# A change to a kernel

A Trainium2 kernel in raw Bass for eight cores. Each change is traced through the code before it is run; then its result is given, and at the end why.

## The inputs

From the reference program:

~~~python
D_MODEL = 1024
BATCH = 8
SEQ = 2048
DEPTH = 1
DEC_BATCH = 128
DEC_SEQ = 4
CONV_DIM = D_MODEL
CONV_WIDTH = 31
SSM_EXPAND = 2
SSM_DIM = SSM_EXPAND * D_MODEL
SSM_HEAD_DIM = 64
SSM_HEADS = SSM_DIM // SSM_HEAD_DIM
SSM_GROUPS = 8
SSM_STATE = 128
SSM_CONV_WIDTH = 4
SSM_CHUNK = 128
SSM_XBC = SSM_DIM + 2 * SSM_GROUPS * SSM_STATE
IN_SIZES = (CONV_DIM, CONV_DIM, CONV_DIM, SSM_DIM, SSM_XBC, SSM_HEADS, D_MODEL, D_MODEL)
IN_PROJ_DIM = 3 * CONV_DIM + SSM_DIM + SSM_XBC + SSM_HEADS + 2 * D_MODEL
EPS = 1e-6
def setup_inputs(seed: int = 0) -> dict:
    key = jax.random.key(seed)
    ks = jax.random.split(key, 26)
    f32 = jnp.float32
    def nrm(k, shape, s):
        return jax.random.normal(k, shape, f32) * s
    dt0 = jnp.exp(jax.random.uniform(ks[19], (DEPTH, SSM_HEADS), f32,
                                     minval=math.log(1e-3), maxval=math.log(1e-1)))
    return {
        'x_prompt': nrm(ks[0], (BATCH, SEQ, D_MODEL), 1.0),
        'x_sample': nrm(ks[1], (DEC_BATCH, DEC_SEQ, D_MODEL), 1.0),
        'c_prompt': nrm(ks[2], (BATCH, D_MODEL), 1.0),
        'c_sample': nrm(ks[3], (DEC_BATCH, D_MODEL), 1.0),
        'state_conf_conv': nrm(ks[4], (DEPTH, DEC_BATCH, CONV_WIDTH - 1, CONV_DIM), 1.0),
        'state_ssm_conv': nrm(ks[5], (DEPTH, DEC_BATCH, SSM_CONV_WIDTH - 1, SSM_XBC), 1.0),
        'state_ssm': nrm(ks[6], (DEPTH, DEC_BATCH, SSM_HEADS, SSM_HEAD_DIM, SSM_STATE), 0.1),
        'w_ada': nrm(ks[7], (DEPTH, D_MODEL, 3 * D_MODEL), 0.1 * D_MODEL ** -0.5),
        'b_ada': nrm(ks[8], (DEPTH, 3 * D_MODEL), 0.01),
        'g_pre': 1.0 + nrm(ks[9], (DEPTH, D_MODEL), 0.01),
        'g_post': 1.0 + nrm(ks[10], (DEPTH, D_MODEL), 0.01),
        'w_in': nrm(ks[11], (DEPTH, D_MODEL, IN_PROJ_DIM), D_MODEL ** -0.5),
        'conf_dw_w': nrm(ks[12], (DEPTH, CONV_WIDTH, CONV_DIM), CONV_WIDTH ** -0.5),
        'conf_dw_b': nrm(ks[13], (DEPTH, CONV_DIM), 0.01),
        'conf_ln_g': 1.0 + nrm(ks[14], (DEPTH, CONV_DIM), 0.01),
        'conf_ln_b': nrm(ks[15], (DEPTH, CONV_DIM), 0.01),
        'w_conf_out': nrm(ks[16], (DEPTH, CONV_DIM, D_MODEL), CONV_DIM ** -0.5),
        'ssm_dw_w': nrm(ks[17], (DEPTH, SSM_CONV_WIDTH, SSM_XBC), SSM_CONV_WIDTH ** -0.5),
        'ssm_dw_b': nrm(ks[18], (DEPTH, SSM_XBC), 0.01),
        'ssm_dt_bias': dt0 + jnp.log(-jnp.expm1(-dt0)),
        'ssm_a_log': jnp.log(jax.random.uniform(ks[20], (DEPTH, SSM_HEADS), f32, minval=1.0, maxval=16.0)),
        'ssm_d': 1.0 + nrm(ks[21], (DEPTH, SSM_HEADS), 0.01),
        'ssm_norm_g': 1.0 + nrm(ks[22], (DEPTH, SSM_DIM), 0.01),
        'w_ssm_out': nrm(ks[23], (DEPTH, SSM_DIM, D_MODEL), SSM_DIM ** -0.5),
        'w_o': nrm(ks[24], (DEPTH, D_MODEL, D_MODEL), D_MODEL ** -0.5),
    }
~~~

## The kernel

This version passes the check below. Parts that the changes do not touch are left out, as marked.

~~~python
import contextlib
import numpy as np
import concourse.bass as bass
import concourse.mybir as mybir
from concourse.bass_utils import run_bass_kernel_spmd
F32 = mybir.dt.float32
BF16 = mybir.dt.bfloat16
AF = mybir.ActivationFunctionType
ALU = mybir.AluOpType
D = 1024
NCORE = 8
SEQ = 2048
NT = SEQ + 64
NB = 4
EPS = 1e-6
OFF_VAL, OFF_GLU, OFF_GATE, OFF_Z, OFF_XS, OFF_B, OFF_C, OFF_DT, OFF_MC, OFF_MS = (
    0, 1024, 2048, 3072, 5120, 7168, 8192, 9216, 9248, 10272)
PC_SDW, PC_GPRE, PC_GPOST, PC_BADA, PC_LNG, PC_LNB, PC_SDWB, PC_NG = (0, 128, 136, 144, 168, 176, 184, 216)
K_ID, K_TRI, K_SUT, K_PRM, K_DTB, K_A, K_D, K_CT, K_BD, K_SAME, K_SEQ, K_N = (
# ... lines 20 to 23 left out
    def up(self, *key):
        self.n += self.step
        self.at[key] = self.n
        return self.sem, self.step
# ... lines 28 to 38 left out
def v3(ap, a):
    return ap.rearrange("p (a b) -> p a b", a=a)
# ... lines 41 to 52 left out
def build_pass(known):
# ... lines 54 to 56 left out
    def tally(name, step=1):
        t = Tally(stack.enter_context(nc.semaphore(name)), step, None if known is None else known[name])
        tallies[name] = t
        return t
    def ring(name, n):
        return [tally("%s%d" % (name, i), 16) for i in range(n)]
    def din(name, shape):
        return nc.dram_tensor(name, list(shape), F32, kind="ExternalInput").ap()
    def dout(name, shape):
        return nc.dram_tensor(name, list(shape), F32, kind="ExternalOutput").ap()
    xp = din("xp", [SEQ, D])
    xs_in = din("xs", [64, D])
# ... lines 69 to 71 left out
    w_ada = din("w_ada", [12, 128, 8, 256])
    ka = din("ka", [128, 384])
    w_vg = din("w_vg", [2, 128, 8192])
    w_gt = din("w_gt", [8, 128, 1024])
# ... lines 76 to 96 left out
    def sb(name, shape, dtype, place):
        n = 1
        for d_ in shape[1:]:
            n *= d_
        off = (place[0] + 31) // 32 * 32
        place[0] = off + n * (4 if dtype == F32 else 2)
        assert place[0] <= 229344, (name, place[0])
        return nc.alloc_sbuf_tensor_at(name, list(shape), dtype, offset=off)[:]
    ps = [stack.enter_context(nc.psum_tensor("ps%d" % i, [128, 512], F32))[:] for i in range(8)]
    def psb(i):
        return ps[i].bitcast(BF16)
    r0 = [16512]
    KF = sb("KF", [128, K_N], F32, r0)
    KB = sb("KB", [128, 1408], BF16, r0)
    identb, trib, bmk = KB[:, 0:128], KB[:, 128:256], s16(KB[:, 256:1280])
    negm = KB[:, 1280:1408]
    dth = sb("dth", [128, 16, 32], BF16, r0)
    dtl = sb("dtl", [128, 16, 32], BF16, r0)
    onesb = sb("onesb", [128, 128], BF16, r0)
    modT = sb("modT", [128, 24, 17], F32, r0)
    G_all = sb("G_all", [128, 8, 17], F32, r0)
    wdt = sb("wdt", [128, 8, 32], BF16, r0)
    epsb = sb("epsb", [128, 1], F32, r0)
    ssx = sb("ssx", [128, 3, 4], F32, r0)
    ssd = sb("ssd", [128, 4, 5], F32, r0)
    dts = sb("dts", [64, 6, 32], F32, r0)
    xtail = sb("xtail", [128, 8, 4, 3], F32, r0)
    yns0 = (r0[0] + 31) // 32 * 32
    yn_s = sb("yn_s", [128, 16, 64], BF16, r0)
    hT = sb("hT", [128, 8, NT], BF16, r0)
    v = sb("v", [128, 8, NT], BF16, r0)
    v0 = r0[0] - 8 * NT * 2
    RB0 = r0[0]
# ... lines 130 to 134 left out
    prm = KF[:, K_PRM:K_PRM + 232]
    dtb_bc, a_bc, D_fm = KF[:, K_DTB:K_DTB + 32], KF[:, K_A:K_A + 32], KF[:, K_D:K_D + 16]
    scT = v3(KF[:, K_CT:K_CT + 136], 8)
    bdtri, samem, seqm = KF[0:64, K_BD:K_BD + 64], KF[0:64, K_SAME:K_SAME + 64], KF[0:64, K_SEQ:K_SEQ + 16]
    dtv, ecv, cdv, dendv, ncum = (dt_all[:, i] for i in range(5))
    dt_s, dta_s, e_s, dend_s, dtm_s, dtn_s = (dts[:, i] for i in range(6))
# ... lines 141 to 153 stand in the diff
    ust = [sb("ust%d" % i, [128, 512], BF16, pa1) for i in range(4)]
# ... lines 155 to 161 stand in the diff
    assert pa1[0] <= x0 + 164 * 512
# ... lines 163 to 169 stand in the diff
    sil = [sb("sil%d" % i, [128, 4, 128], F32, pa2) for i in range(3)]
# ... lines 171 to 230 left out
    junk = sb("junk", [128, 512], BF16, pd)
# ... lines 232 to 239 stand in the diff
    xtail_out, conf_out, yn_in = tally("xtail_out", 16), tally("conf_out", 16), tally("yn_in", 16)
    xs_in_ = tally("xs_in", 16)
    xo_in, y_out = ring("xo_in", 4), ring("y_out", 4)
    SRC = {"wg": w_wg, "c1": w_c1, "c2": w_c2, "wo": w_wo}
    COLS = {"wg": 6144, "c1": 2048, "c2": 3072, "wo": 4096}
    def slot(kind, i):
        return (i + 1) % 2 if kind == "wg" else i % 2
    def wtile(kind, i):
        return rb[slot(kind, i)][:, 0:COLS[kind]]
# ... lines 249 to 255 stand in the diff
    for j in range(16):
        ORDER += [("tp", 16 + j)] + [("gt", 6 + i) for i in range(9 * j // 16, 9 * (j + 1) // 16)]
    ORDER += [("gt", j) for j in range(15, 25)] + [("stat", 0)] + [("gt", j) for j in range(25, 30)]
    for j in range(34):
        ORDER += [("ln", j)] + ([("gt", 30 + j)] if j < 10 else [])
# ... lines 261 to 263 left out
    def seq_at(s):
        return 64 + (s + 1 if s < 8 else s + 2), 4 * (s % 8)
# ... lines 266 to 317 left out
    with nc.Block() as block:
        @block.tensor
        def _(e):
# ... lines 321 to 334 stand in the diff
                for dc in (range(16) if part == 0 else range(16, 24)):
                    ins = e.transpose(ps[7][:, dc * 17:dc * 17 + 17], modR[:, dc * 128:(dc + 1) * 128], identf[0:17, 0:17])
                ins.then_inc(*pe_done.up("turn", part))
            def pro(k):
                if k < NB:
                    e.wait_ge(*dve_done["xn", k, 3])
                    for q in range(4):
                        r = 4 * k + q
                        if r >= 3:
                            e.wait_ge(*act_done["hT", r - 3])
# ... lines 345 to 351 stand in the diff
                    e.wait_ge(*act_done["hT", 14])
                    for kc in range(8):
                        ins = e.transpose(psb(5)[:, kc * 64:(kc + 1) * 64], xns[:, kc * 128:(kc + 1) * 128], identb[0:64, 0:64])
                    ins.then_inc(*pe_done.up("xt", k, 0))
            def vg(n):
                h, i = tile(n)
                a, np_ = rows(i)
                if h == 0:
                    e.wait_ge(*(act_done["hT", i // 4 * 4 + 3] if i < 16 else dve_done["hTs"]))
                if n in (0, 17):
                    e.wait_ge(*vg_in[h].total())
# ... lines 363 to 368 left out
                ins.then_inc(*pe_done.up("vg", n))
            def dt_proj():
                for i in range(16):
                    for kc in range(8):
                        e.matmul(ps[5][:, i * 32:(i + 1) * 32], lhsT=hT[:, kc, i * 128:(i + 1) * 128], rhs=wdt[:, kc, :],
                                 start=(kc == 0), stop=(kc == 7))
                for kc in range(8):
                    ins = e.matmul(ps[6][0:64, 0:32], lhsT=hT[:, kc, SEQ:NT], rhs=wdt[:, kc, :], start=(kc == 0), stop=(kc == 7))
                ins.then_inc(*pe_done.up("dt"))
            def cums():
                e.wait_ge(*dve_done["dtl"])
                e.wait_ge(*dve_done["modT", 1])
# ... lines 381 to 384 left out
                e.matmul(ps[6][0:64, 64:96], lhsT=samem, rhs=dta_s, start=True, stop=True).then_inc(*pe_done.up("cq"))
            def toep(z):
# ... lines 387 to 390 left out
                for j in range(8):
                    G = a + j
                    n = 22 * h + G // 6
                    if G % 6 == 0:
                        if n >= 3:
                            e.wait_ge(*dve_done["tv", n - 3])
# ... lines 397 to 404 stand in the diff
                            pe_done.also("tp", z)
                    elif j == 7:
                        ins.then_inc(*pe_done.up("tp", z))
            def gate(m):
# ... lines 409 to 420 stand in the diff
            def stat():
# ... lines 422 to 427 left out
                ins.then_inc(*pe_done.up("stat"))
# ... lines 429 to 434 stand in the diff
                if i < 16:
                    for q in range(4):
                        ins = e.transpose(bank.rearrange("p (c q t) -> p q c t", c=4, q=4)[:, q], Y4[:, h, 4 * i + q, :], identf)
# ... lines 438 to 442 left out
                ins.then_inc(*pe_done.up("ln", n))
# ... lines 444 to 447 left out
            turn(0)
            pro(0)
            for k in range(4):
# ... lines 451 to 466 stand in the diff
                    toep(n)
                elif kind == "gt":
                    gate(n)
                elif kind == "stat":
# ... lines 471 to 668 left out
            for i in range(17):
# ... lines 670 to 672 left out
                np_ = 128 if i < 16 else 64
                for half in range(2):
                    for kc in range(8):
                        ins = e.matmul(ps[2 * (i % 4) + half][0:np_, :], lhsT=merged[:, kc, i * 128:i * 128 + np_],
                                       rhs=v3(wtile("wo", half), 8)[:, kc, :], start=(kc == 0), stop=(kc == 7))
                ins.then_inc(*pe_done.up("o", i))
        @block.scalar
        def _(e):
            e.wait_ge(*kf_in["kf"])
# ... lines 682 to 699 stand in the diff
                    e.wait_ge(*pe_done["xt", k, q])
                    for kc in (2 * q, 2 * q + 1):
                        ins = e.activation(out=hT[:, kc, blk(k)], in_=psb(4 + r % 3)[:, (kc % 2) * 512:(kc % 2) * 512 + 512], func=AF.Identity,
                                           bias=modT[:, kc, 0:1], scale=G_all[:, kc, 0:1])
                    ins.then_inc(*act_done.up("hT", r))
            def glu(n):
                np_ = rows(tile(n)[1])[1]
                e.wait_ge(*pe_done["vg", n])
                if n >= 2:
                    e.wait_ge(*dve_done["u", n - 2])
                e.activation(out=sgl[n % 2][0:np_, :], in_=ps[2 * (n % 2) + 1][0:np_, :], func=AF.Sigmoid).then_inc(*act_done.up("sgl", n))
# ... lines 711 to 721 stand in the diff
                e.wait_ge(*pe_done["gt", m])
                e.activation(out=v[:, GO[c], blk(k)], in_=ps[m % 4][:, 0:wid(k)], func=AF.Silu).then_inc(*act_done.up("gt", m))
            def ln(n):
                h, i = 1 - n // 17, n % 17
                e.wait_ge(*pe_done["ln", n])
                if n >= 3:
                    e.wait_ge(*dve_done["vt", n - 3])
                for c in range(4):
                    cc = 4 * h + c
# ... lines 731 to 734 left out
                    ins = e.activation(out=dst, in_=src, func=AF.Silu, bias=prm[:, PC_LNB + cc:PC_LNB + cc + 1],
                                       scale=prm[:, PC_LNG + cc:PC_LNG + cc + 1])
                ins.then_inc(*act_done.up("sil", n))
            def row(r):
                e.wait_ge(*pe_done["ada", 2 * r + 1])
                e.activation(out=modR[:, 512 * r:512 * r + 512], in_=ps[r if r < 4 else 7][0:17, :], func=AF.Copy).then_inc(*act_done.up("mr", r))
            row(0)
            row(1)
            row(2)
            row(3)
            pro(0)
            for k in range(4):
# ... lines 747 to 763 stand in the diff
                elif kind == "cq":
                    e.wait_ge(*pe_done["cq"])
                    e.activation(out=ecv, in_=v3(ps[5], 16), func=AF.Exp)
                    e.activation(out=cdv, in_=v3(ps[7], 16), func=AF.Exp)
                    e.activation(out=e_s, in_=ps[6][0:64, 32:64], func=AF.Exp).then_inc(*act_done.up("ec"))
                    e.wait_ge(*dve_done["dendd"])
# ... lines 770 to 777 stand in the diff
                    e.wait_ge(*dve_done["var"])
                    e.activation(out=mst[:, 1, :], in_=mst[:, 2, :], func=AF.Ln, bias=epsb).then_inc(*act_done.up("lnv"))
                    e.wait_ge(*act_done["lnv"])
                    e.activation(out=mst[:, 1, :], in_=mst[:, 1, :], func=AF.Exp, scale=-0.5).then_inc(*act_done.up("rstdv"))
# ... lines 782 to 784 left out
            def item(k, u, j):
# ... lines 786 to 788 left out
                if k == "p":
# ... lines 790 to 793 left out
                    e.activation(out=xpad[u % 2][:, j, 3:515], in_=bank, func=AF.Copy).then_inc(*act_done.up("ev", "p", u, j))
                elif k == "c":
# ... lines 796 to 798 left out
                    e.activation(out=xact[u % 2][:, j, :], in_=bank, func=AF.Silu, bias=prm[:, col:col + 1]).then_inc(
# ... lines 800 to 804 left out
            def decay(u, c):
# ... lines 806 to 810 left out
                for h in range(4):
                    ins = e.activation(out=Et[c % 2][:, h, :], in_=ps[5 + c % 2][:, h * 128:(h + 1) * 128], func=AF.Exp,
                                       bias=ncum[:, 4 * s + c, 4 * g + h:4 * g + h + 1])
# ... lines 814 to 876 left out
            for n in range(-1, 33):
                for s in range(8):
# ... lines 879 to 896 left out
                    if n + 1 < 32 and s == 5:
                        e.wait_ge(*pe_done["ptb", n + 1])
                        e.activation(out=Btok[(n + 1) % 2], in_=v3(psb(4)[:, 0:512], 4), func=AF.Copy).then_inc(*act_done.up("Btok", n + 1))
                    if 0 <= n < 32 and (n % 4, s) in STEP_AT:
                        step(n // 4, *STEP_AT[n % 4, s])
            for m in range(80):
                if m == 45:
# ... lines 904 to 906 left out
                    for half in range(2):
                        e.wait_ge(*pe_done["gg", 2 + half])
                        e.activation(out=GGs[:, half * 512:half * 512 + 512], in_=ps[(7, 2)[half]][0:64, :], func=AF.Copy).then_inc(
# ... lines 910 to 917 left out
            for i in range(17):
                np_ = 128 if i < 16 else 64
# ... lines 920 to 924 left out
                for half in range(2):
                    if i or half:
                        e.wait_ge(*act_done["osq", i if half else i - 1, 1 - half])
                    e.activation(out=junk[0:np_, :], in_=ps[2 * (i % 4) + half][0:np_, :], func=AF.Square,
                                 accum_out=ssd[0:np_, i % 4, half:half + 1]).then_inc(*act_done.up("osq", i, half))
                e.wait_ge(*dve_done["oss", i])
                e.activation(out=ssd[0:np_, i % 4, 3:4], in_=ssd[0:np_, i % 4, 2:3], func=AF.Ln, bias=epsb[0:np_, :], scale=1.0 / D).then_inc(
                    *act_done.up("oln", i))
                e.wait_ge(*act_done["oln", i])
                e.activation(out=ssd[0:np_, i % 4, 4:5], in_=ssd[0:np_, i % 4, 3:4], func=AF.Exp, scale=-0.5).then_inc(*act_done.up("ors", i))
        @block.vector
        def _(e):
            g4 = lambda ap: ap.rearrange("p a (b c) -> p a b c", b=16)
            e.wait_ge(*act_done["a_bc"])
            e.tensor_scalar(out=a_bc, in0=a_bc, scalar1=-1.0, scalar2=None, op0=ALU.mult).then_inc(*dve_done.up("a_bc"))
# ... lines 940 to 964 stand in the diff
                    e.wait_ge(*dve_done["st4"])
                    e.tensor_tensor(out=g4(hT[:, :, SEQ:NT]), in0=g4(st4), in1=modT[:, 0:8, 1:17].unsqueeze(3).broadcast_to([128, 8, 16, 4]),
                                    op=ALU.add).then_inc(*dve_done.up("hTs"))
            def glu(n):
                h, i = tile(n)
                np_ = rows(i)[1]
# ... lines 971 to 980 left out
                e.tensor_tensor(out=ust[n % 4][0:np_, :], in0=t[0:np_, :], in1=val[0:np_, :], op=ALU.mult).then_inc(*dve_done.up("u", n))
# ... lines 982 to 992 stand in the diff
                w = min(6, 128 - a)
                e.wait_ge(*pe_done["tb", n])
                if n == 0:
                    e.wait_ge(*ka_in["ka"])
# ... lines 997 to 999 left out
                e.tensor_tensor(out=Y4[:, h, :, a:a + w], in0=ps[4 + n % 3][:, 0:82 * w].rearrange("p (g b) -> p b g", g=w),
                                in1=cvb[:, h:h + 1, a:a + w].broadcast_to([128, 82, w]), op=ALU.add).then_inc(*dve_done.up("tv", n))
            def moments(h, b0, b1):
                e.wait_ge(*dve_done["tv", 22 * h + 21])
                for b in range(b0, b1):
                    ins = e.bn_stats(out=bst[h][:, b, :], in_=Y4[:, h, b, :])
                if b1 == 82:
                    ins.then_inc(*dve_done.up("bn", h))
# ... lines 1008 to 1014 stand in the diff
            def gated(n):
# ... lines 1016 to 1018 left out
                e.wait_ge(*act_done["gt", 19 if h else 39])
# ... lines 1020 to 1022 left out
            e.wait_ge(*pe_done["turn", 0])
            e.tensor_tensor(out=modT[:, 0:16, :], in0=v3(ps[7][:, 0:272], 16), in1=prm[:, PC_BADA:PC_BADA + 16].unsqueeze(2).broadcast_to([128, 16, 17]),
                            op=ALU.add).then_inc(*dve_done.up("modT", 0))
            e.wait_ge(*dve_done["modT", 0])
            e.scalar_tensor_tensor(out=G_all, in0=modT[:, 8:16, :], scalar=1.0,
                                   in1=prm[:, PC_GPRE:PC_GPRE + 8].unsqueeze(2).broadcast_to([128, 8, 17]),
                                   op0=ALU.add, op1=ALU.mult).then_inc(*dve_done.up("G_all"))
            for k in range(4):
                pro(k + 1)
# ... lines 1032 to 1041 stand in the diff
            e.wait_ge(*dve_done["dtp"])
# ... lines 1043 to 1046 left out
            e.scalar_tensor_tensor(out=dt_s, in0=dtm_s, scalar=0.0, in1=dt_s, op0=ALU.max, op1=ALU.add).then_inc(*dve_done.up("dt"))
            e.wait_ge(*dve_done["dt"])
            e.tensor_tensor(out=dtav, in0=dtv, in1=a_bc.unsqueeze(1).broadcast_to([128, 16, 32]), op=ALU.mult)
            e.tensor_tensor(out=dta_s, in0=dt_s, in1=a_bc[0:64, :], op=ALU.mult).then_inc(*dve_done.up("dta"))
            e.wait_ge(*dve_done["dta"])
            e.tensor_copy(out=dth, in_=dtav).then_inc(*dve_done.up("dth"))
# ... lines 1053 to 1063 stand in the diff
                    e.tensor_copy(out=dtm_s, in_=ps[6][0:64, 32:64]).then_inc(*dve_done.up("ncum"))
                    e.wait_ge(*dve_done["ncum"])
# ... lines 1066 to 1073 stand in the diff
                        moments(1, 0, 82)
# ... lines 1075 to 1084 left out
                elif kind == "stat":
                    e.wait_ge(*pe_done["stat"])
                    e.tensor_scalar(out=mst[:, 0, :], in0=ps[7][:, 0:82], scalar1=1.0 / 16.0, scalar2=None, op0=ALU.mult).then_inc(*dve_done.up("mean"))
                    e.wait_ge(*dve_done["mean"])
                    e.tensor_tensor(out=mst[:, 2, :], in0=mst[:, 0, :], in1=mst[:, 0, :], op=ALU.mult).then_inc(*dve_done.up("msq"))
                    e.wait_ge(*dve_done["msq"])
                    e.scalar_tensor_tensor(out=mst[:, 2, :], in0=ps[7][:, 82:164], scalar=1.0 / 16.0, in1=mst[:, 2, :], op0=ALU.mult,
                                           op1=ALU.subtract).then_inc(*dve_done.up("var"))
# ... lines 1093 to 1098 left out
            def mt(u, c):
# ... lines 1100 to 1104 left out
                e.tensor_tensor(out=MT[c % 2], in0=Et[c % 2], in1=cbm[:, c:c + 1, :].broadcast_to([128, 4, 128]), op=ALU.mult).then_inc(
# ... lines 1106 to 1202 left out
            for n in range(-1, 33):
                for s in range(8):
# ... lines 1205 to 1218 left out
                    if n + 1 < 32:
                        if s == 6:
# ... lines 1221 to 1223 left out
                            e.tensor_tensor(out=cbm, in0=v3(ps[4], 4), in1=tri.unsqueeze(1).broadcast_to([128, 4, 128]), op=ALU.mult).then_inc(
# ... lines 1225 to 1232 left out
            for m in range(80):
                dc, k = divmod(m % 40, 5)
                if m == 41:
# ... lines 1236 to 1239 left out
                    e.tensor_tensor(out=g4(ggr_s), in0=modT[:, 16:24, 1:17].unsqueeze(3).broadcast_to([128, 8, 16, 4]),
                                    in1=gp.unsqueeze(2).unsqueeze(3).broadcast_to([128, 8, 16, 4]), op=ALU.mult).then_inc(*dve_done.up("ggr"))
# ... lines 1242 to 1245 left out
            for i in range(17):
                np_ = 128 if i < 16 else 64
                e.wait_ge(*act_done["osq", i, 1])
                s_ = ssd[0:np_, i % 4, :]
                e.tensor_tensor(out=s_[:, 2:3], in0=s_[:, 0:1], in1=s_[:, 1:2], op=ALU.add).then_inc(*dve_done.up("oss", i))
# ... lines 1251 to 1259 left out
        def _(e):
            e.dma_start(out=KB, in_=kb).then_inc(*kb_in.up("kb"))
            e.dma_start(out=wdt, in_=w_dt).then_inc(*kb_in.up("wdt"))
# ... lines 1263 to 1270 stand in the diff
            def fetch(kind, i):
                e.dma_start(out=wtile(kind, i), in_=SRC[kind][i]).then_inc(*w_in_[slot(kind, i)].up(kind, i))
            def fetch_t(i):
                if i >= 2:
                    e.wait_ge(*dve_done["ex", 4 * (i - 2) + 3])
# ... lines 1276 to 1284 stand in the diff
                        e.wait_ge(*t[z // 16])
                if z >= 2:
# ... lines 1287 to 1317 stand in the diff
                if i >= 2 or g:
                    e.wait_ge(*pe_done["Y", "s", g if i >= 2 else g - 1, (i - 2) % 4])
                e.dma_start(out=h0T[i % 2].rearrange("p a b -> p (a b)"), in_=st_hT[g, i]).then_inc(*h0T_in[i % 2].up(g, i))
            def taps4(g):
                for j in (2, 3, 0, 1):
# ... lines 1323 to 1325 left out
                    e.tensor_tensor(out=Dg[:, j], in0=identb.unsqueeze(1).broadcast_to([128, 4, 128]),
                                    in1=prm[:, c0_:c0_ + 97:32].unsqueeze(2).broadcast_to([128, 4, 128]), op=ALU.mult).then_inc(
# ... lines 1328 to 1347 left out
            def masked_b(g, q):
# ... lines 1349 to 1351 left out
                e.tensor_tensor(out=Bm, in0=Bt_s.unsqueeze(1).broadcast_to([64, 4, 128]),
                                in1=seqm[:, 4 * q:4 * q + 4].unsqueeze(2).broadcast_to([64, 4, 128]), op=ALU.mult).then_inc(*pool_done.up("Bm", g, q))
# ... lines 1354 to 1443 left out
            for dc in range(8):
                for k in range(5):
                    m = 40 + 5 * dc + k
                    e.wait_ge(*dve_done["mg", m])
                    e.tensor_tensor(out=merged[:, dc, blk(k)], in0=merged[:, dc, blk(k)], in1=sgc[m % 2][:, 0:wid(k)], op=ALU.add).then_inc(
# ... lines 1449 to 1454 left out
            for i in range(17):
                np_ = 128 if i < 16 else 64
                e.wait_ge(*dve_done["o", i])
                e.wait_ge(*xo_in[i % 4][i])
                e.tensor_tensor(out=ot[i % 4][0:np_, :], in0=ot[i % 4][0:np_, :], in1=xo[i % 4][0:np_, :], op=ALU.add).then_inc(
                    *pool_done.up("y", i))
# ... lines 1461 to 1473 stand in the diff
                t = ust[n % 4].rearrange("p (c g) -> p c g", c=4)
# ... lines 1475 to 1497 left out
            for i in range(3):
                ada(i)
            for i in range(4):
# ... lines 1501 to 1524 stand in the diff
                write_u(n)
# ... lines 1526 to 1629 left out
def make_in_maps(inputs):
# ... lines 1631 to 1658 left out
    for c in range(NCORE):
        s = slice(16 * c, 16 * c + 16)
        m = dict(shared)
        kc = kf.copy()
# ... lines 1663 to 1679 left out
def kernel(**inputs):
# ... lines 1681 to 1689 left out
    for c in range(NCORE):
# ... lines 1691 to 1694 left out
        xt, xr = np.zeros((3, 4096), np.float32), np.zeros((64, 4096), np.float32)
# ... lines 1696 to 1706 left out
~~~

## The check

Each version is built for the chip and then run in the instruction-level simulator with its race detector on. The run must end, and the outputs must be finite and agree with the reference within bounds. A version can fail by a data race, a semaphore race, a deadlock, NaN or inf, wrong values, a read of memory that it has not written, or a refusal by the build. The simulator fills memory that was never written with NaN and refuses most reads of bytes that still belong to an earlier tile.

## Change 1, to the kernel above

~~~diff
--- before.py
+++ after.py
@@ -141,13 +141,16 @@
     pa = [x0]
     Y4 = sb("Y4", [128, 2, 82, 128], F32, pa)
     ex0 = pa[0]
-    Tx = [sb("Tx%d" % i, [128, 8, 2, 128], BF16, pa) for i in range(2)]
+    Tx = [sb("Tx%d" % i, [128, 8, 2, 128], BF16, pa) for i in range(2)] + [sb("Tx2", [128, 8, 2, 128], BF16, [RB0 + 8192])]
     KA = sb("KA", [128, 384], F32, pa)
     cvb, quads = v3(KA[:, 0:256], 2), KA[:, 256:384]
     mst = sb("mst", [128, 3, 82], F32, pa)
     pa1 = [x0]
     wa = [sb("wa%d" % i, [128, 8, 256], F32, pa1) for i in range(3)]
+    wa.append(sb("wa3", [128, 8, 256], F32, list(pa1)))
     xt = [sb("xt%d" % i, [128, 1024], F32, pa1) for i in range(4)]
+    pv = [v0]
+    xt += [sb("xt%d" % i, [128, 1024], F32, pv) for i in range(4, 8)]
     assert pa1[0] <= x0 + 82 * 512
     pa1 = [x0 + 82 * 512]
     wv1 = sb("wv1", [128, 8192], BF16, pa1)
@@ -155,7 +158,7 @@
     sgl = [sb("sgl%d" % i, [128, 512], F32, pa1) for i in range(2)]
     usp = sb("usp", [128, 512], F32, pa1)
     dtav = sb("dtav", [128, 16, 32], F32, list(pa1))
-    xn = sb("xn", [128, 4, 1024], BF16, pa1)
+    xn = [sb("xn0", [128, 4, 1024], BF16, pa1), sb("xn1", [128, 4, 1024], BF16, [RB0 + 16384])]
     st4 = sb("st4", [128, 8, 64], F32, list(pa1))
     xst = sb("xst", [64, 1024], F32, pa1)
     xns = sb("xns", [64, 1024], BF16, pa1)
@@ -163,7 +166,7 @@
     U4 = sb("U4", [128, 82, 128], BF16, [v0])
     modR = sb("modR", [17, 3072], F32, [v0 + 5 * NT * 2])
     wv0 = sb("wv0", [128, 8192], BF16, [RB0])
-    wgt = [sb("wgt%d" % i, [128, 1024], BF16, [RB0 + 2048 * i]) for i in range(6)]
+    wgt = [sb("wgt%d" % i, [128, 1024], BF16, [RB0 + 2048 * i]) for i in range(4)]
     U5 = [sb("U5%d" % i, [128, 8, 83], BF16, [RB0 + 12288 + 1344 * i]) for i in range(2)]
     Tc = [sb("Tc%d" % i, [128, 32, 2, 32], BF16, [RB0 + 16384 + 4096 * i]) for i in range(2)]
     pa2 = [ex0]
@@ -232,8 +235,8 @@
     rb = [nc.alloc_sbuf_tensor_at("rb%d" % i, [128, 6144], BF16, offset=RB0 + 12288 * i)[:] for i in range(2)]
     pe_done, act_done, dve_done, pool_done = tally("pe_done"), tally("act_done"), tally("dve_done"), tally("pool_done")
     kf_in, kb_in, hist_in = tally("kf_in", 16), tally("kb_in", 16), tally("hist_in", 16)
-    wada_in, x_in, w_in_ = ring("wada_in", 3), ring("x_in", 4), ring("w_in", 2)
-    ka_in, vg_in, gt_in, tc_in = tally("ka_in", 16), ring("vg_in", 2), ring("gt_in", 6), ring("tc_in", 2)
+    wada_in, x_in, w_in_ = ring("wada_in", 4), ring("x_in", 8), ring("w_in", 2)
+    ka_in, vg_in, gt_in, tc_in = tally("ka_in", 16), ring("vg_in", 2), ring("gt_in", 4), ring("tc_in", 2)
     ud_out, u4_in, cs_in, up_out = ring("ud_out", 4), ring("u4_in", 3), tally("cs_in", 16), ring("up_out", 2)
     h0f_in, h0T_in, hs_out, yn_out = ring("h0f_in", 2), ring("h0T_in", 2), ring("hs_out", 2), ring("yn_out", 2)
     ht_out, raw_out = ring("ht_out", 2), tally("raw_out", 16)
@@ -249,7 +252,7 @@
     def w_ready(kind, i):
         return w_in_[slot(kind, i)][kind, i]
     GO = (6, 7, 5, 4, 0, 1, 2, 3)
-    ORDER = [("vg", 17), ("vg", 18), ("cq", 0)]
+    ORDER = [("vg", 17), ("turn", 0), ("vg", 18), ("cq", 0)]
     for j in range(8):
         ORDER += [("vg", 19 + j), ("tp", 2 * j), ("tp", 2 * j + 1)]
     ORDER += [("vg", 27 + j) for j in range(7)] + [("gt", j) for j in range(6)]
@@ -321,14 +324,15 @@
             e.wait_ge(*kf_in["kf"])
             e.wait_ge(*act_done["scT"])
             def ada(i):
-                e.wait_ge(*wada_in[i % 3][i])
+                t = i % 3 if i < 11 else 3
+                e.wait_ge(*wada_in[t][i])
                 if i == 8:
                     e.wait_ge(*dve_done["modT", 0])
                 if i == 10:
                     e.wait_ge(*act_done["mr", 4])
                 for kc in range(8):
                     ins = e.matmul(ps[min(i // 2, 4) if i < 8 else 7][0:17, 256 * (i % 2):256 * (i % 2) + 256], lhsT=scT[:, kc, :],
-                                   rhs=wa[i % 3][:, kc, :], start=(kc == 0), stop=(kc == 7))
+                                   rhs=wa[t][:, kc, :], start=(kc == 0), stop=(kc == 7))
                 ins.then_inc(*pe_done.up("ada", i))
             def turn(part):
                 e.wait_ge(*act_done["mr", 3 if part == 0 else 5])
@@ -345,7 +349,7 @@
                         for kc in (2 * q, 2 * q + 1):
                             for i in range(4):
                                 ins = e.transpose(psb(4 + r % 3)[:, (kc % 2) * 512 + i * 128:(kc % 2) * 512 + i * 128 + 128],
-                                                  xn[:, i, kc * 128:(kc + 1) * 128], identb)
+                                                  xn[k % 2][:, i, kc * 128:(kc + 1) * 128], identb)
                         ins.then_inc(*pe_done.up("xt", k, q))
                 else:
                     e.wait_ge(*dve_done["xns"])
@@ -397,8 +401,8 @@
                         else:
                             e.wait_ge(*dve_done["dendd"])
                     out = ps[4 + n % 3][:, 82 * (G % 6):82 * (G % 6) + 82]
-                    e.matmul(out, lhsT=Tx[z % 2][:, j, 0, :], rhs=U5[z % 2][:, j, 1:83], start=True, stop=False)
-                    ins = e.matmul(out, lhsT=Tx[z % 2][:, j, 1, :], rhs=U5[z % 2][:, j, 0:82], start=False, stop=True)
+                    e.matmul(out, lhsT=Tx[z % 3][:, j, 0, :], rhs=U5[z % 2][:, j, 1:83], start=True, stop=False)
+                    ins = e.matmul(out, lhsT=Tx[z % 3][:, j, 1, :], rhs=U5[z % 2][:, j, 0:82], start=False, stop=True)
                     if n in ends(z) and (G % 6 == 5 or G == 127):
                         ins.then_inc(*pe_done.up("tb", n))
                         if j == 7:
@@ -409,12 +413,12 @@
                 c, k = divmod(m, 5)
                 cc = GO[c]
                 if k == 0:
-                    e.wait_ge(*gt_in[c % 6][cc])
+                    e.wait_ge(*gt_in[c % 4][cc])
                 if m >= 4:
                     e.wait_ge(*act_done["gt", m - 4])
                 else:
                     e.wait_ge(*dve_done["u", 33 if m < 2 else 32])
-                w = v3(wgt[c % 6], 8)
+                w = v3(wgt[c % 4], 8)
                 for kc in range(8):
                     ins = e.matmul(ps[m % 4][:, 0:wid(k)], lhsT=w[:, kc, :], rhs=hT[:, kc, blk(k)], start=(kc == 0), stop=(kc == 7))
                 ins.then_inc(*pe_done.up("gt", m))
@@ -429,6 +433,7 @@
             def ln(n):
                 h, i = 1 - n // 17, n % 17
                 e.wait_ge(*dve_done["nm", i])
+                e.wait_ge(*pool_done["nm", i])
                 if n >= 4:
                     e.wait_ge(*act_done["sil", n - 4])
                 bank = ps[4 + n % 4]
@@ -451,16 +456,18 @@
                 pro(k + 1)
                 for i in range(4 * k, 4 * k + 4):
                     vg(i)
-                if k:
-                    ada(7 + k)
             vg(16)
+            ada(8)
+            ada(9)
+            dt_proj()
+            ada(10)
             ada(11)
-            dt_proj()
-            turn(1)
             e.wait_ge(*ka_in["ka"])
             for kind, n in ORDER:
                 if kind == "vg":
                     vg(n)
+                elif kind == "turn":
+                    turn(1)
                 elif kind == "cq":
                     cums()
                 elif kind == "tp":
@@ -682,18 +689,9 @@
             e.activation(out=scT, in_=scT, func=AF.Silu).then_inc(*act_done.up("scT"))
             e.activation(out=a_bc, in_=a_bc, func=AF.Exp).then_inc(*act_done.up("a_bc"))
             e.wait_ge(*pool_done["ones"])
-            def rms(k, np_):
-                w = 4 if k < NB else 1
-                e.wait_ge(*dve_done["ss", k])
-                e.activation(out=ssx[0:np_, 1, 0:w], in_=ssx[0:np_, 0, 0:w], func=AF.Ln, bias=epsb[0:np_, :], scale=1.0 / D).then_inc(
-                    *act_done.up("ln", k))
-                e.wait_ge(*act_done["ln", k])
-                e.activation(out=ssx[0:np_, 2, 0:w], in_=ssx[0:np_, 1, 0:w], func=AF.Exp, scale=-0.5).then_inc(*act_done.up("rs", k))
             def pro(k):
                 if k == NB:
-                    rms(k, 64)
                     return
-                rms(k, 128)
                 e.wait_ge(*dve_done["G_all"])
                 for q in range(4):
                     r = 4 * k + q
@@ -711,11 +709,11 @@
             def spread(z):
                 e.wait_ge(*tc_in[z // 4 % 2][z // 4])
                 e.wait_ge(*pool_done["zero"])
-                if z >= 2:
-                    e.wait_ge(*pe_done["tp", z - 2])
+                if z >= 3:
+                    e.wait_ge(*pe_done["tp", z - 3])
                 for c in (2, 3):
                     r = slice(32 * c, 32 * c + 32)
-                    ins = e.activation(out=Tx[z % 2][r, :, :, r], in_=Tc[z // 4 % 2][r, 8 * (z % 4):8 * (z % 4) + 8], func=AF.Copy)
+                    ins = e.activation(out=Tx[z % 3][r, :, :, r], in_=Tc[z // 4 % 2][r, 8 * (z % 4):8 * (z % 4) + 8], func=AF.Copy)
                 ins.then_inc(*act_done.up("ex", z))
             def gate(m):
                 c, k = divmod(m, 5)
@@ -747,17 +745,17 @@
                 pro(k + 1)
                 for i in range(4 * k, 4 * k + 4):
                     glu(i)
-                if k == 2:
-                    row(4)
             glu(16)
-            row(5)
+            row(4)
             e.wait_ge(*dve_done["dtabs"])
             e.activation(out=ncum, in_=ncum, func=AF.Exp)
             e.activation(out=dtn_s, in_=dtn_s, func=AF.Exp).then_inc(*act_done.up("dtx"))
             e.wait_ge(*act_done["dtx"])
             e.activation(out=dtv, in_=ncum, func=AF.Ln, bias=1.0)
             e.activation(out=dt_s, in_=dtn_s, func=AF.Ln, bias=1.0).then_inc(*act_done.up("dtl"))
+            row(5)
             spread(0)
+            spread(1)
             for kind, n in ORDER:
                 if kind == "vg":
                     glu(n)
@@ -770,8 +768,8 @@
                     e.activation(out=dendv, in_=dendv, func=AF.Exp).then_inc(*act_done.up("dend"))
                     e.activation(out=dend_s, in_=dend_s, func=AF.Exp).then_inc(*act_done.up("dend_s"))
                 elif kind == "tp":
-                    if n + 1 < 32:
-                        spread(n + 1)
+                    if n + 2 < 32:
+                        spread(n + 2)
                 elif kind == "gt":
                     gate(n)
                 elif kind == "stat":
@@ -940,25 +938,26 @@
             e.wait_ge(*kb_in.total())
             def pro(k):
                 if k < NB:
-                    if k:
-                        e.wait_ge(*pe_done["xt", k - 1, 3])
+                    if k >= 2:
+                        e.wait_ge(*pe_done["xt", k - 2, 3])
+                    xb = xt[4 * (k % 2):4 * (k % 2) + 4]
                     for i in range(4):
-                        e.wait_ge(*x_in[i][k, i])
-                        ins = e.scalar_tensor_tensor(out=xn[:, i, :], in0=xt[i], scalar=1.0, in1=xt[i], op0=ALU.mult, op1=ALU.mult,
-                                                     accum_out=ssx[:, 0, i:i + 1])
+                        e.wait_ge(*x_in[4 * (k % 2) + i][k])
+                        ins = e.scalar_tensor_tensor(out=xn[k % 2][:, i, :], in0=xb[i], scalar=1.0, in1=xb[i], op0=ALU.mult, op1=ALU.mult,
+                                                     accum_out=ssx[:, k % 2, i:i + 1])
                     ins.then_inc(*dve_done.up("ss", k))
-                    e.wait_ge(*act_done["rs", k])
+                    e.wait_ge(*pool_done["rs", k])
                     e.wait_ge(*dve_done["ss", k])
                     for i in range(4):
-                        e.tensor_scalar(out=xn[:, i, :], in0=xt[i], scalar1=ssx[:, 2, i:i + 1], scalar2=None, op0=ALU.mult).then_inc(
+                        e.tensor_scalar(out=xn[k % 2][:, i, :], in0=xb[i], scalar1=ssx[:, 2, i:i + 1], scalar2=32.0, op0=ALU.mult, op1=ALU.mult).then_inc(
                             *dve_done.up("xn", k, i))
                 else:
                     e.wait_ge(*xs_in_["x"])
                     e.scalar_tensor_tensor(out=xns, in0=xst, scalar=1.0, in1=xst, op0=ALU.mult, op1=ALU.mult,
                                            accum_out=ssx[0:64, 0, 0:1]).then_inc(*dve_done.up("ss", k))
-                    e.wait_ge(*act_done["rs", k])
+                    e.wait_ge(*pool_done["rs", k])
                     e.wait_ge(*dve_done["ss", k])
-                    e.tensor_scalar(out=xns, in0=xst, scalar1=ssx[0:64, 2, 0:1], scalar2=None, op0=ALU.mult).then_inc(*dve_done.up("xns"))
+                    e.tensor_scalar(out=xns, in0=xst, scalar1=ssx[0:64, 2, 0:1], scalar2=32.0, op0=ALU.mult, op1=ALU.mult).then_inc(*dve_done.up("xns"))
                     e.wait_ge(*pe_done["xt", k, 0])
                     e.tensor_tensor(out=g4(st4), in0=psb(5)[:, 0:512].rearrange("p (a b c) -> p a b c", a=8, b=16),
                                     in1=G_all[:, :, 1:17].unsqueeze(3).broadcast_to([128, 8, 16, 4]), op=ALU.mult).then_inc(*dve_done.up("st4"))
@@ -982,11 +981,11 @@
             def spread(z):
                 e.wait_ge(*tc_in[z // 4 % 2][z // 4])
                 e.wait_ge(*pool_done["zero"])
-                if z >= 2:
-                    e.wait_ge(*pe_done["tp", z - 2])
+                if z >= 3:
+                    e.wait_ge(*pe_done["tp", z - 3])
                 for c in (0, 1):
                     r = slice(32 * c, 32 * c + 32)
-                    ins = e.tensor_copy(out=Tx[z % 2][r, :, :, r], in_=Tc[z // 4 % 2][r, 8 * (z % 4):8 * (z % 4) + 8])
+                    ins = e.tensor_copy(out=Tx[z % 3][r, :, :, r], in_=Tc[z // 4 % 2][r, 8 * (z % 4):8 * (z % 4) + 8])
                 ins.then_inc(*dve_done.up("ex", z))
             def conv_out(n):
                 h, a = n // 22, 6 * (n % 22)
@@ -1008,7 +1007,7 @@
             def norm(i):
                 if i == 0:
                     e.wait_ge(*act_done["rstdv"])
-                for b in (range(4 * i, 4 * i + 4) if i < 16 else [seq_at(s)[0] for s in range(16)]):
+                for b in (range(4 * i, 4 * i + 2) if i < 16 else [seq_at(s)[0] for s in range(8)]):
                     ins = e.tensor_scalar(out=Y4[:, :, b, :], in0=Y4[:, :, b, :], scalar1=mst[:, 0, b:b + 1], scalar2=mst[:, 1, b:b + 1],
                                           op0=ALU.subtract, op1=ALU.mult)
                 ins.then_inc(*dve_done.up("nm", i))
@@ -1032,10 +1031,6 @@
                 for i in range(4 * k, 4 * k + 4):
                     glu(i)
             glu(16)
-            e.wait_ge(*pe_done["turn", 1])
-            e.tensor_tensor(out=modT[:, 16:24, :], in0=v3(ps[7][:, 272:408], 8),
-                            in1=prm[:, PC_BADA + 16:PC_BADA + 24].unsqueeze(2).broadcast_to([128, 8, 17]), op=ALU.add).then_inc(
-                *dve_done.up("modT", 1))
             e.wait_ge(*pe_done["dt"])
             e.tensor_tensor(out=dendv, in0=v3(ps[5], 16), in1=dtb_bc.unsqueeze(1).broadcast_to([128, 16, 32]), op=ALU.add)
             e.tensor_tensor(out=dtm_s, in0=ps[6][0:64, 0:32], in1=dtb_bc[0:64, :], op=ALU.add).then_inc(*dve_done.up("dtp"))
@@ -1053,11 +1048,17 @@
             e.wait_ge(*dve_done["dth"])
             e.tensor_tensor(out=dtl, in0=dtav, in1=dth, op=ALU.subtract).then_inc(*dve_done.up("dtl"))
             spread(0)
+            spread(1)
             for kind, n in ORDER:
                 if kind == "vg":
                     glu(n)
                     if n >= 27:
                         moments(0, 12 * (n - 27), min(12 * (n - 27) + 12, 82))
+                elif kind == "turn":
+                    e.wait_ge(*pe_done["turn", 1])
+                    e.tensor_tensor(out=modT[:, 16:24, :], in0=v3(ps[7][:, 272:408], 8),
+                                    in1=prm[:, PC_BADA + 16:PC_BADA + 24].unsqueeze(2).broadcast_to([128, 8, 17]), op=ALU.add).then_inc(
+                        *dve_done.up("modT", 1))
                 elif kind == "cq":
                     e.wait_ge(*act_done["ec"])
                     e.tensor_scalar(out=ncum, in0=v3(ps[5], 16), scalar1=-1.0, scalar2=None, op0=ALU.mult)
@@ -1066,8 +1067,8 @@
                     e.tensor_tensor(out=dendv, in0=v3(ps[7], 16), in1=ncum, op=ALU.add)
                     e.tensor_tensor(out=dend_s, in0=ps[6][0:64, 64:96], in1=dtm_s, op=ALU.subtract).then_inc(*dve_done.up("dendd"))
                 elif kind == "tp":
-                    if n + 1 < 32:
-                        spread(n + 1)
+                    if n + 2 < 32:
+                        spread(n + 2)
                     for b in ends(n):
                         conv_out(b)
                     if n == 31:
@@ -1263,8 +1264,14 @@
             e.memset(onesb, 1.0)
             e.memset(epsb, EPS).then_inc(*pool_done.up("ones"))
             for i in range(2):
-                ins = e.memset(Tx[i], 0.0)
-            ins.then_inc(*pool_done.up("zero"))
+                e.memset(Tx[i], 0.0)
+            def rms(k, np_):
+                w = 4 if k < NB else 1
+                e.wait_ge(*dve_done["ss", k])
+                if k:
+                    e.wait_ge(*(dve_done["xn", k - 1, 3]))
+                e.tensor_scalar(out=ssx[0:np_, 2, 0:w], in0=ssx[0:np_, k % 2, 0:w], scalar1=EPS * D, scalar2=-0.5, op0=ALU.add,
+                                op1=ALU.pow).then_inc(*pool_done.up("rs", k))
             e.wait_ge(*wada_in[1][1])
             for j in range(2):
                 e.dma_start(out=wv0[:, 4096 * j:4096 * j + 4096], in_=w_vg[0, :, 4096 * j:4096 * j + 4096]).then_inc(*vg_in[0].up(j))
@@ -1276,9 +1283,9 @@
                     e.wait_ge(*act_done["ex", 4 * (i - 2) + 3])
                 e.dma_start(out=Tc[i % 2].rearrange("p a b c -> p (a b c)"), in_=w_tc[i]).then_inc(*tc_in[i % 2].up(i))
             def fetch_g(c):
-                if c >= 6:
-                    e.wait_ge(*pe_done["gt", 5 * (c - 6) + 4])
-                e.dma_start(out=wgt[c % 6], in_=w_gt[GO[c]]).then_inc(*gt_in[c % 6].up(GO[c]))
+                if c >= 4:
+                    e.wait_ge(*pe_done["gt", 5 * (c - 4) + 4])
+                e.dma_start(out=wgt[c % 4], in_=w_gt[GO[c]]).then_inc(*gt_in[c % 4].up(GO[c]))
             def line_up(z):
                 if z % 16 == 0:
                     for t in u4_in:
@@ -1287,31 +1294,44 @@
                     e.wait_ge(*pe_done["tp", z - 2])
                 a = 8 * (z % 16)
                 e.tensor_copy(out=U5[z % 2][:, :, 1:83], in_=U4[:, :, a:a + 8].rearrange("p b g -> p g b")).then_inc(*pool_done.up("ul", z))
-            e.wait_ge(*dve_done["ss", 2])
+            for k in range(4):
+                rms(k, 128)
             for j in range(2):
                 e.dma_start(out=wv1[:, 4096 * j:4096 * j + 4096], in_=w_vg[1, :, 4096 * j:4096 * j + 4096]).then_inc(*vg_in[1].up(j))
             for h in range(2):
                 e.dma_start(out=ud[h, :, :, 64:82, :].rearrange("c t b g -> (c t) (b g)"),
                             in_=st_cs[h].rearrange("c t b g -> (c t) (b g)")).then_inc(*cs_in.up(h))
+            rms(NB, 64)
+            e.wait_ge(*pe_done["xt", 3, 3])
             fetch_t(0)
+            fetch_t(1)
             e.wait_ge(*pe_done["vg", 16])
-            fetch_t(1)
+            e.memset(Tx[2], 0.0)
             for i in range(2):
-                e.memset(U5[i][:, :, 0:1], 0.0)
-            for c in range(6):
+                ins = e.memset(U5[i][:, :, 0:1], 0.0)
+            ins.then_inc(*pool_done.up("zero"))
+            for c in range(4):
                 fetch_g(c)
             for z in range(32):
                 line_up(z)
                 if z % 4 == 3 and z < 24:
                     fetch_t(z // 4 + 2)
-                if z == 19:
-                    fetch_g(6)
-                if z == 27:
-                    fetch_g(7)
+                if z == 17:
+                    fetch_g(4)
+                if z == 25:
+                    fetch_g(5)
             e.wait_ge(*dve_done["ex", 31])
             e.wait_ge(*act_done["ex", 31])
             e.wait_ge(*pe_done["tp", 31])
             fetch("wg", 0)
+            fetch_g(6)
+            fetch_g(7)
+            e.wait_ge(*act_done["rstdv"])
+            for i in range(17):
+                for b in (range(4 * i + 2, 4 * i + 4) if i < 16 else [seq_at(s)[0] for s in range(8, 16)]):
+                    ins = e.tensor_scalar(out=Y4[:, :, b, :], in0=Y4[:, :, b, :], scalar1=mst[:, 0, b:b + 1], scalar2=mst[:, 1, b:b + 1],
+                                          op0=ALU.subtract, op1=ALU.mult)
+                ins.then_inc(*pool_done.up("nm", i))
             e.wait_ge(*pe_done["gt", 39])
             fetch("wg", 1)
             def old(g, i):
@@ -1461,13 +1481,17 @@
         @block.sync
         def _(e):
             def ada(i):
-                if i >= 3:
+                if i == 11:
+                    e.wait_ge(*dve_done["xn", 2, 1])
+                elif i >= 3:
                     e.wait_ge(*pe_done["ada", i - 3])
-                e.dma_start(out=wa[i % 3], in_=w_ada[i]).then_inc(*wada_in[i % 3].up(i))
+                t = i % 3 if i < 11 else 3
+                e.dma_start(out=wa[t], in_=w_ada[i]).then_inc(*wada_in[t].up(i))
             def x(k, i):
-                if k:
-                    e.wait_ge(*dve_done["xn", k - 1, i])
-                e.dma_start(out=xt[i], in_=xp[512 * k + 128 * i:512 * k + 128 * i + 128, :]).then_inc(*x_in[i].up(k, i))
+                if k >= 2:
+                    e.wait_ge(*dve_done["xn", k - 2, i])
+                j = 4 * (k % 2) + i
+                e.dma_start(out=xt[j], in_=xp[512 * k + 128 * i:512 * k + 128 * i + 128, :]).then_inc(*x_in[j].up(k))
             def write_u(n):
                 h, i = tile(n)
                 e.wait_ge(*dve_done["u", n])
@@ -1501,24 +1525,21 @@
                 x(0, i)
             for i in range(3, 8):
                 ada(i)
+            for k in range(1, 3):
+                for i in range(4):
+                    x(k, i)
+            e.dma_start(out=xst, in_=xs_in).then_inc(*xs_in_.up("x"))
             for i in range(4):
-                x(1, i)
-            for i in range(4):
-                x(2, i)
-            e.dma_start(out=xst, in_=xs_in).then_inc(*xs_in_.up("x"))
+                x(3, i)
             for n in range(4):
                 write_u(n)
-            for i in range(4):
-                x(3, i)
-            ada(8)
+            for i in range(8, 12):
+                ada(i)
             for n in range(4, 8):
                 write_u(n)
-            ada(9)
             e.dma_start(out=KA, in_=ka).then_inc(*ka_in.up("ka"))
             for n in range(8, 12):
                 write_u(n)
-            ada(10)
-            ada(11)
             written(8, 9, 10, 11)
             read_u(0, 0)
             for n in range(12, 17):
~~~

### Trace

1. Hunks in order.
   - SBUF: `Tx2` at RB0+8192; `wa3` at `list(pa1)`; `xt4..7` from v0; `xn1` at RB0+16384; `wgt` cut to 4.
   - Rings: `wada_in` 4, `x_in` 8, `gt_in` 4. ORDER gains `("turn", 0)`.
   - PE: `ada` slot t, `xn[k % 2]`, `Tx[z % 3]`, `wgt[c % 4]`, `ln` waits `pool_done["nm", i]`, `ada(8..11)` and `turn(1)` move.
   - ACT: `rms` removed, `spread` two ahead, `row(4)` and `row(5)` move.
   - DVE: `pro` uses two buffers, `norm` is halved, modT part 1 moves.
   - Pool: `rms` with pow, `zero` later, fetches re-timed, half the normalisation.
   - Sync: loads reordered.

2. Bytes in the RB area. `wv0` is RB0..+16384. `wgt` is 4×2048 = +0..8192. `Tx2` is 8·2·128·2 = 4096, so +8192..12288. `U5` is +12288..14976. `Tc` is +16384..24576, and `xn1` (8192 bytes) is exactly that range. `Tx2`, `U5` and `wgt` are first written on Pool after `e.wait_ge(*pe_done["vg", 16])`, when `wv0`'s last reader is done. `Tc` arrives by `fetch_t(0)` and `fetch_t(1)` after `pe_done["xt", 3, 3]`, the last read of `xn1` (k = 1 and 3). At the end, `fetch("wg", 0)` takes slot 1 (+12288..24576) after ex 31 on both engines and tp 31. `fetch("wg", 1)` takes slot 0 after gt 39, which follows tp 31 on PE. These overlaps are ordered.

3. Bytes near x0. `wa0..2` take 24576, then `xt0..3` take 16384, ending at 40960 ≤ 41984. `wa3` lies on `xt0` and `xt1`. Is `xt0/xt1` still needed when ada 11 loads? They serve k = 0 and 2, and the load waits `dve_done["xn", 2, 1]`, the last read of `xt1`. Y4 h=0 comes later, behind `pe_done["tb", n]`, after PE's ada(11). Closed.

4. Bytes at v0. `xt4..7` span 0..16384. `U4` spans 0..20992; `modR` starts at 5·2112·2 = 21120. Could `read_u(0, 0)` overwrite `xt4..7` early? It follows `written(8, 9, 10, 11)`; u 8..11 come on DVE after `pro(3)`, the last reader of `xt4..7`. `modR` is read by `turn(1)` before any gate on PE. Gates c = 0..2 write v rows 6, 7, 5 (from 21120 up), beyond U4. Row 4 begins with m = 15, after tp 31, when U4 has been consumed. Closed.

5. `x_in` and `wada_in`. Slot j = 4(k%2)+i gets k = 0, 2 or 1, 3. `x(2, i)` waits `xn 0, i`, itself after the wait for `x_in[i][0]`, so no two loads share a semaphore in flight. `wada_in[3]` has one user, i = 11. Keys `up(k)` and `[k]` agree in form with `up(i)` and `[i]` of `wada_in`.

6. Norm arithmetic. Pool computes (ss + 1024·eps)^-0.5 and DVE multiplies by 32 = sqrt(1024): the same as (ss/1024 + eps)^-0.5. Operands are SBUF fp32, legal memory for Pool. The Trainium skill does not say whether Pool's elementwise path takes pow; nothing printed refuses it.

7. `ssx` hazards. Sums for k go to column k%2; the result is column 2. `rms(k)` waits ss k and, for k ≥ 1, `xn k-1, 3`, so column 2 is not overwritten while still read. DVE overwrites column 0 at k = 2 after its own earlier wait for rs 0. For k = 4 the row slice is 0:64 on both sides. `xn[0]` at k = 2 waits `pe_done["xt", 0, 3]`; k = 3 waits xt 1, 3. Ordered.

8. Is there a prologue cycle? Pool blocks in `rms(3)` until ss 3, which follows DVE `glu(4..7)`. Those need vg 4..7 on `wv0`, already issued by Pool before `rms(0)`. Sync runs x(2) (xn 0), x(3) (xn 1), write_u 0..3, then ada(8..11): pe ada 5, 6, 7 and xn 2, 1. DVE reaches xn 2, 1 in `pro(2)`, right after glu 0..3, so sync reaches write_u(4..7) and glu 8..11 get their ust slots. `rms(NB)` then needs ss 4, in `pro(4)` after glu 11. `wv1` is issued before it and is needed only at vg 17. No cycle.

9. Bank 7. PE runs `ada(8)` (waits modT 0), `ada(9)`, `dt_proj` (banks 5, 6), `ada(10)` (waits mr 4), `ada(11)`. ACT `row(4)` waits ada 9 and copies bank 7; `row(5)` waits ada 11. `turn(1)` waits mr 5. `cums` waits modT 1, produced after DVE reads columns 272..408. `dt_proj` into bank 5 follows `vg(16)`, which waits hTs, hence st4's read; bank 6 is covered by hT 14. No collision.

10. Is there a cycle around the moved turn? ACT: row(4), dtabs, dtx, dtl, row(5), spread(0), spread(1), glu(17). DVE's dt chain needs `pe_done["dt"]`, before ada(10). PE vg 17 then turn(1), which needs mr 5, ahead of ACT's spreads. DVE does glu(17), then turn, then glu(18), PE's order. The spreads need Tc 0 and `zero`, both from Pool after vg 16. ACT's handling of an unmatched kind ends in lines left out, so whether "turn" falls into a catch-all there cannot be read.

11. `zero` now rides on the second U5 memset. Tx0, Tx1 and Tx2 memsets precede it on Pool. The GPSIMD page of the Trainium skill says each core takes its share of the next instruction after its own share of the last, and completion needs all eight cores. The last completion therefore covers the earlier memsets.

12. Spread by hand. At tp 0, spread(2) fills Tx2 with no tp wait. At tp 1, spread(3) waits tp 0. At tp 14, spread(16) waits tp 13 and Tc group 4, fetched at Pool z = 11 after ex 11. At tp 29, spread(31) waits tp 28. DVE finishes `conv_out(ends(n-1))` before spread(n+2), so PE's tv waits for tp n-1 are not behind it. `fetch_t(2)` at z = 3 waits ex 3, made at item tp 1. No cycle.

13. Gate weights. `fetch_g(4)` at z = 17 waits gt 4, which stands before tp 16. `fetch_g(5)` at z = 25 waits gt 9: i = 3 falls at j = 7, after tp 23 and before tp 24. `fetch_g(6)` waits gt 14 (after tp 31), `fetch_g(7)` gt 19 (c = 3, already fetched). Need for c = 6 starts at gt 30. Each fits.

14. Halved norm. DVE takes blocks 4i and 4i+1 plus sequences 65..72; Pool takes 4i+2 and 4i+3 plus 74..81. The sets are disjoint and complete. Pool waits `rstdv`, which stands behind var and hence the mean. `fetch_g(7)` precedes that wait and needs only gt 19, before stat. PE `ln` waits for both halves; n ≥ 17 meets the same i. Pool's next wait, gt 39, is interleaved with ln on PE, and Pool has issued everything ln needs. Closed.

15. No fault is found on the printed lines. The riskiest new access is `xt4..7` under U4, closed by `written(8, 9, 10, 11)` before `read_u(0, 0)`. The remaining doubts are pow on Pool and ACT's unseen branch for "turn". A pass is forecast.

Verdict before the run: it passes the check (chance of passing: 80 in 100).

### Result

The version was refused by the build.

~~~text
AssertionError: tensor_scalar on nc.gpsimd: op0=add and op1=pow must each be one of bypass, add, subtract, mult, max, min, is_equal, is_gt, is_ge, is_le, is_lt, the Pool engine's TENSOR_SCALAR op set (neuron-cc: NCC_IXCG966 "Instruction engine check failed (Pool)"; a bit-vector op pair is a Vector-engine-only form there, NCC_IBIR766). not_equal and the bit-vector ops run on nc.vector.tensor_scalar; divide, pow, mod and abs_max on neither engine's tensor_scalar
  line 1625, in build_nc: _, known = build_pass(None)
  line 1260, in build_pass: @block.gpsimd
  line 1298, in _: rms(k, 128)
  line 1273, in rms: e.tensor_scalar(out=ssx[0:np_, 2, 0:w], in0=ssx[0:np_, k % 2, 0:w], scalar1=EPS * D, scalar2=-0.5, op0=ALU.add,
~~~

## Trying a fix

The build refuses the Pool `tensor_scalar` in `rms`, reached from `rms(k, 128)`: it pairs `op0=ALU.add` with `op1=ALU.pow`, and pow is outside Pool's listed ops. The message refuses pow on the Vector engine's `tensor_scalar` too, so moving the instruction there cures nothing. The change set this off by moving ACT's `rms` to Pool as a `tensor_scalar` with pow; `rms(NB, 64)` holds the same fault. A repair has to supply (ss/1024 + eps)^-0.5 for all five calls. ACT can, as Ln then Exp, the form the passing version used. Column 1 now holds the sums of odd k, so Ln can work in place on column k % 2 and Exp write column 2. DVE then waits for ACT's `rs` and drops the factor 32, which only pow's unscaled sum needed. Pool keeps a wait for ss 3 before loading `wv1`.

~~~diff
--- before.py
+++ after.py
@@ -690,7 +690,16 @@
             e.activation(out=a_bc, in_=a_bc, func=AF.Exp).then_inc(*act_done.up("a_bc"))
             e.wait_ge(*pool_done["ones"])
+            def rms(k, np_):
+                w = 4 if k < NB else 1
+                e.wait_ge(*dve_done["ss", k])
+                e.activation(out=ssx[0:np_, k % 2, 0:w], in_=ssx[0:np_, k % 2, 0:w], func=AF.Ln, bias=epsb[0:np_, :], scale=1.0 / D).then_inc(
+                    *act_done.up("ln", k))
+                e.wait_ge(*act_done["ln", k])
+                e.activation(out=ssx[0:np_, 2, 0:w], in_=ssx[0:np_, k % 2, 0:w], func=AF.Exp, scale=-0.5).then_inc(*act_done.up("rs", k))
             def pro(k):
                 if k == NB:
+                    rms(k, 64)
                     return
+                rms(k, 128)
                 e.wait_ge(*dve_done["G_all"])
                 for q in range(4):
@@ -947,8 +956,8 @@
                                                      accum_out=ssx[:, k % 2, i:i + 1])
                     ins.then_inc(*dve_done.up("ss", k))
-                    e.wait_ge(*pool_done["rs", k])
+                    e.wait_ge(*act_done["rs", k])
                     e.wait_ge(*dve_done["ss", k])
                     for i in range(4):
-                        e.tensor_scalar(out=xn[k % 2][:, i, :], in0=xb[i], scalar1=ssx[:, 2, i:i + 1], scalar2=32.0, op0=ALU.mult, op1=ALU.mult).then_inc(
+                        e.tensor_scalar(out=xn[k % 2][:, i, :], in0=xb[i], scalar1=ssx[:, 2, i:i + 1], scalar2=None, op0=ALU.mult).then_inc(
                             *dve_done.up("xn", k, i))
                 else:
@@ -956,7 +965,7 @@
                     e.scalar_tensor_tensor(out=xns, in0=xst, scalar=1.0, in1=xst, op0=ALU.mult, op1=ALU.mult,
                                            accum_out=ssx[0:64, 0, 0:1]).then_inc(*dve_done.up("ss", k))
-                    e.wait_ge(*pool_done["rs", k])
+                    e.wait_ge(*act_done["rs", k])
                     e.wait_ge(*dve_done["ss", k])
-                    e.tensor_scalar(out=xns, in0=xst, scalar1=ssx[0:64, 2, 0:1], scalar2=32.0, op0=ALU.mult, op1=ALU.mult).then_inc(*dve_done.up("xns"))
+                    e.tensor_scalar(out=xns, in0=xst, scalar1=ssx[0:64, 2, 0:1], scalar2=None, op0=ALU.mult).then_inc(*dve_done.up("xns"))
                     e.wait_ge(*pe_done["xt", k, 0])
                     e.tensor_tensor(out=g4(st4), in0=psb(5)[:, 0:512].rearrange("p (a b c) -> p a b c", a=8, b=16),
@@ -1266,11 +1275,4 @@
             for i in range(2):
                 e.memset(Tx[i], 0.0)
-            def rms(k, np_):
-                w = 4 if k < NB else 1
-                e.wait_ge(*dve_done["ss", k])
-                if k:
-                    e.wait_ge(*(dve_done["xn", k - 1, 3]))
-                e.tensor_scalar(out=ssx[0:np_, 2, 0:w], in0=ssx[0:np_, k % 2, 0:w], scalar1=EPS * D, scalar2=-0.5, op0=ALU.add,
-                                op1=ALU.pow).then_inc(*pool_done.up("rs", k))
             e.wait_ge(*wada_in[1][1])
             for j in range(2):
@@ -1295,6 +1297,5 @@
                 a = 8 * (z % 16)
                 e.tensor_copy(out=U5[z % 2][:, :, 1:83], in_=U4[:, :, a:a + 8].rearrange("p b g -> p g b")).then_inc(*pool_done.up("ul", z))
-            for k in range(4):
-                rms(k, 128)
+            e.wait_ge(*dve_done["ss", 3])
             for j in range(2):
                 e.dma_start(out=wv1[:, 4096 * j:4096 * j + 4096], in_=w_vg[1, :, 4096 * j:4096 * j + 4096]).then_inc(*vg_in[1].up(j))
@@ -1302,5 +1303,4 @@
                 e.dma_start(out=ud[h, :, :, 64:82, :].rearrange("c t b g -> (c t) (b g)"),
                             in_=st_cs[h].rearrange("c t b g -> (c t) (b g)")).then_inc(*cs_in.up(h))
-            rms(NB, 64)
             e.wait_ge(*pe_done["xt", 3, 3])
             fetch_t(0)
~~~

No pow remains. ACT reads a sum column after ss k; DVE rewrites it for k + 2 only after waiting for rs k. Column 2 is safe because ss k is counted after xn k-1, 3 on the same semaphore. ACT's waits keep the passing version's order, so no cycle is expected. No buffer grows. The refusal may have hidden another fault: the re-timed loads, the moved turn with ACT's left-out branch, or Pool's half of the normalisation. Chance of passing: 77 in 100.

The patched version deadlocked.

~~~text
DeadlockException: Deadlock detected!
simulate(): machine quiescent with 5 timeline(s) still parked — deadlock:
  Core 0: ACT waits for PE, PE waits for DVE, DVE waits for ACT.
  Core 0: ACT is stuck at I-12434 (EventSemaphore, just before kernel.py:742): pe_done (Sem100) is 53 and must be >= 163. PE I-997 (Matmult, kernel.py:405) would add 1, but comes 12 instructions after I-985, where PE is stuck; 1277 more instructions would add to it.
  Core 0: PE is stuck at I-985 (EventSemaphore, just before kernel.py:404): dve_done (Sem102) is 54 and must be >= 57. DVE I-16114 (TensorTensor, kernel.py:989) would add 1, but comes 2 instructions after I-16112, where DVE is stuck; 1089 more instructions would add to it.
[cut]
~~~

### A second try, on top of the first

The first try cured the refusal; the version now builds, and a fault it hid shows. `ORDER` now holds ("turn", 0) between vg 17 and vg 18, and PE and DVE got a branch for it, ACT none. ACT's stop before line 742, the Silu activation of `ln`, needs pe_done 163. Counting PE's increments in order makes 163 the one of `ln(0)`, so the left-out end of ACT's chain very likely calls `ln(n)` for any unmatched kind. Step 15 named this doubt. ACT never reaches `glu(18)`; DVE is held there, with u 18 (line 989), ncum and dendd missing: 54 against 57. PE waits for that dendd in `toep(0)`, so `ln(0)` never comes. The rest of the message is cut. ACT needs a branch that does nothing for "turn", since `row(5)` already stands before the loop.

~~~diff
--- before.py
+++ after.py
@@ -769,4 +769,6 @@
                 if kind == "vg":
                     glu(n)
+                elif kind == "turn":
+                    pass
                 elif kind == "cq":
                     e.wait_ge(*pe_done["cq"])
~~~

ACT goes from glu 17 to glu 18, then cq, which frees DVE and PE; `turn(1)` needs only `row(5)`, already issued. The branch adds no wait, count or buffer. The run has got past the prologue, the rms exchange and the first spreads. What it has not reached is the three-buffer Tx rotation, the four gate slots and Pool's half of the normalisation, where a race could still show, though the trace's orderings hold. Chance of passing: 82 in 100.

The patched version passed the check.

The passing run confirms that, once pow was gone, nothing more than the missing branch kept the version from passing the check; it was not run on a chip. The first try's sentence that ACT's waits keep the passing version's order held for the rms exchange only: `row(4)`, `row(5)` and the spreads had moved, and the unhandled "turn" put a wait for `ln(0)` ahead of `glu(18)`. The patch cures the fault and adds no wait. Given up is the rms arithmetic on Pool: it stays on ACT as Ln and Exp. That the unmatched kind fell into `ln(n)`, and part of the count to 163, rested on left-out lines; the try said "very likely".

## Why change 1 failed

The first rule comes from the build's message: both ops of a Pool `tensor_scalar` must belong to that instruction's op set. Before the change no pow was there, because ACT formed the inverse root by `AF.Ln` and `AF.Exp`. The assertion is raised while the Pool program is being built, so no wait or overlap plays a part in it.

The second rule comes from the code and the deadlocked run: PE, ACT and DVE each walk the same `ORDER`, so a new kind needs a meaning in each of the three chains, doing nothing included. Otherwise an engine may take the kind for another one and wait for work that stands far later in the list. Before the change no entry had a kind unknown to ACT's chain.

On a chip. The build refuses this version, so no program exists and nothing reaches a chip.

The trace in hindsight. Step 6 went wrong. It checked the algebra and the memory and then let pow through because "nothing printed refuses it". Missing evidence was taken as permission for a new operator on a new engine, and step 15 left it as a remaining doubt under a forecast of a pass.

The allowed set itself is printed only in the message, but the code gave a warning. The removed `rms`, and the surviving chains on `mst` and `ssd`, form the inverse root on the scalar engine with `AF.Ln` and then `AF.Exp` at `scale=-0.5`. The other Pool arithmetic printed uses `ALU.mult`, `ALU.add` or `ALU.subtract`. The Pool `tensor_scalar` of step 14 uses `subtract` and `mult`, both in the message's list.

Steps 10 and 15 rightly doubted ACT's handling of "turn", and the first try's run showed that doubt to be a real second fault, hidden by the refusal. Step 10 could not settle it from the printed lines, but PE and DVE had each received a branch and ACT none, which deserved more weight in the forecast.

The trip numbers of steps 12 and 13 hold. In step 2 the second `U5` tile ends at +14960 (1344 + 1328 bytes past +12288); 14976 counts the padding of its stride, and no overlap turns on it. Step 10 has a harmless slip: it says that Tc 0 and `zero` both come from Pool after vg 16, but `fetch_t(0)` is issued before `e.wait_ge(*pe_done["vg", 16])`, behind `pe_done["xt", 3, 3]` as step 2 has it; only `zero` comes after vg 16.

To carry over. When a change moves arithmetic to Pool, check each `op0` and `op1` of a `tensor_scalar` against that instruction's own op set; `pow` is refused there on Pool and Vector alike. When a change adds a kind to a list that several engines walk, check that each engine's chain handles it, even if only by doing nothing.
